# A change to a kernel

A Trainium2 kernel in raw Bass. Each change is traced through the code before it is run; then its result is given, and at the end why.

## The inputs

From the reference program:

~~~python
D_MODEL = 2048
BATCH = 1
SEQ = 256
DEPTH = 1
CHUNK = 64
N_META = 16
LEFT_PAD = CHUNK - N_META
Q_BLOCK = 128
MLA_HEADS = 16
Q_LORA = 512
KV_LORA = 512
QK_NOPE = 128
QK_ROPE = 64
V_HEAD = 128
MLA_WIDTH = MLA_HEADS * V_HEAD
MLA_SCALE = (QK_NOPE + QK_ROPE) ** -0.5
RET_HEADS = 8
RET_DK = 256
RET_DV = 256
RET_WIDTH = RET_HEADS * RET_DV
ROPE_BASE = 10000.0
IN_SIZES = (Q_LORA, KV_LORA, QK_ROPE, RET_HEADS * RET_DK, RET_HEADS * RET_DK, RET_WIDTH, RET_WIDTH, D_MODEL, D_MODEL)
IN_WIDTH = sum(IN_SIZES)
N_GROUPS = 4
EXPERTS_PER_GROUP = 8
N_EXPERTS = N_GROUPS * EXPERTS_PER_GROUP
TOP_K = 2
D_FF_EXPERT = 512
MOE_BLOCK = 128
ALPHA = (2.0 * DEPTH) ** 0.25
BETA = (8.0 * DEPTH) ** -0.25
LN_EPS = 1e-5
kernel_name = 'hybrid_mla_retention_hmoe_deepnorm'
_drawn_inputs = setup_inputs
def setup_inputs(seed: int = 0) -> dict:
    key = jax.random.key(seed)
    ks = jax.random.split(key, 24)
    f32 = jnp.float32
    def nrm(k, shape, scale):
        return jax.random.normal(k, shape, f32) * scale
    return {
        'x': nrm(ks[0], (BATCH, SEQ, D_MODEL), 1.0),
        'meta': nrm(ks[1], (N_META, D_MODEL), 1.0),
        'ln_in_g': 1.0 + nrm(ks[2], (D_MODEL,), 0.02),
        'ln_in_b': nrm(ks[3], (D_MODEL,), 0.02),
        'w_in': nrm(ks[4], (DEPTH, D_MODEL, IN_WIDTH), D_MODEL ** -0.5),
        'w_uq': nrm(ks[5], (DEPTH, Q_LORA, MLA_HEADS * (QK_NOPE + QK_ROPE)), Q_LORA ** -0.5),
        'w_ukv': nrm(ks[6], (DEPTH, KV_LORA, MLA_HEADS * (QK_NOPE + V_HEAD)), KV_LORA ** -0.5),
        'cq_g': 1.0 + nrm(ks[7], (DEPTH, Q_LORA), 0.02),
        'ckv_g': 1.0 + nrm(ks[8], (DEPTH, KV_LORA), 0.02),
        'ret_gn_g': 1.0 + nrm(ks[9], (DEPTH, RET_WIDTH), 0.02),
        'w_pa': nrm(ks[10], (DEPTH, MLA_WIDTH, D_MODEL), BETA * MLA_WIDTH ** -0.5),
        'w_pb': nrm(ks[11], (DEPTH, RET_WIDTH, D_MODEL), BETA * RET_WIDTH ** -0.5),
        'w_out': nrm(ks[12], (DEPTH, D_MODEL, D_MODEL), BETA * D_MODEL ** -0.5),
        'ln1_g': 1.0 + nrm(ks[13], (DEPTH, D_MODEL), 0.02),
        'ln1_b': nrm(ks[14], (DEPTH, D_MODEL), 0.02),
        'w_group': nrm(ks[15], (DEPTH, D_MODEL, N_GROUPS), D_MODEL ** -0.5),
        'b_group': nrm(ks[16], (DEPTH, N_GROUPS), 0.01),
        'w_expert': nrm(ks[17], (DEPTH, D_MODEL, N_EXPERTS), D_MODEL ** -0.5),
        'b_expert': nrm(ks[18], (DEPTH, N_EXPERTS), 0.01),
        'w1': nrm(ks[19], (DEPTH, N_EXPERTS, D_MODEL, D_FF_EXPERT), D_MODEL ** -0.5),
        'w3': nrm(ks[20], (DEPTH, N_EXPERTS, D_MODEL, D_FF_EXPERT), D_MODEL ** -0.5),
        'w2': nrm(ks[21], (DEPTH, N_EXPERTS, D_FF_EXPERT, D_MODEL), BETA * D_FF_EXPERT ** -0.5),
        'ln2_g': 1.0 + nrm(ks[22], (DEPTH, D_MODEL), 0.02),
        'ln2_b': nrm(ks[23], (DEPTH, D_MODEL), 0.02),
    }
def setup_inputs(seed=0):
    import zlib
    import numpy as np
    out = dict(_drawn_inputs(seed))
    spreads = {}
    factors = {'w_uq': 2.671,
     'cq_g': 8.0,
     'ckv_g': 8.0,
     'ret_gn_g': 32.166,
     'b_expert': 16.603,
     'ln2_g': 22.495,
     'ln2_b': 22.981,
     'b_group': 40.806}
    for name, (base, spread) in spreads.items():
        noise = np.random.default_rng([zlib.crc32(name.encode()), seed]).standard_normal(out[name].shape)
        drawn = base * np.exp(spread * noise) if base else spread * noise
        out[name] = __import__('jax').numpy.asarray(drawn.astype(out[name].dtype))
    for name, factor in factors.items():
        out[name] = (out[name] * factor).astype(out[name].dtype)
    return out
~~~

## The kernel

This version passes the check below. Parts that the changes do not touch are left out, as marked.

~~~python
from contextlib import ExitStack
import concourse.bass as bass
from concourse import mybir
F32 = mybir.dt.float32
F32R = mybir.dt.float32r
I32 = mybir.dt.int32
U32 = mybir.dt.uint32
ALU = mybir.AluOpType
ACT = mybir.ActivationFunctionType
AXX = mybir.AxisListType.X
P = 128
D_MODEL = 2048
KD = D_MODEL // P
N_META = 16
SEQ = 256
TT = SEQ // P
# ... lines 17 to 32 left out
N_GROUPS, PER_GROUP = 4, 8
N_EXP = N_GROUPS * PER_GROUP
FF = 512
KF = FF // P
SLOTS = 64
# ... lines 38 to 42 left out
HELD = 4
# ... lines 44 to 46 left out
N_KV = N_KR + 1
N_Q = N_KV + MLA_PAIRS
# ... lines 49 to 54 left out
def need(eng, sem, value):
    if not isinstance(value, int) or value > 0:
        eng.wait_ge(sem, value)
class Chain:
    def __init__(self, eng, sem):
        self.eng, self.sem, self.count, self.shift = eng, sem, 0, 0
# ... lines 61 to 69 left out
def moe_trunk(nc, ins, out):
# ... lines 71 to 73 left out
    def place(name, shape, at, dtype=F32):
        size = 4
        for s in shape[1:]:
            size *= s
        assert base + at + size <= end, (name, base + at + size, end)
        return nc.alloc_sbuf_tensor_at(name, shape, dtype, offset=base + at)
    def sem(name):
        return ctx.enter_context(nc.semaphore(name))
    with ctx:
# ... lines 83 to 135 left out
        K0 = 204800
# ... lines 137 to 163 left out
        ps = ctx.enter_context(nc.psum_tensor("ps", [P, 8, 512], F32))
# ... lines 165 to 235 left out
        def rows(w, u, c0, width=512):
            return w[512 * u:512 * (u + 1), bass.ds(c0, width)].rearrange("(k p) n -> p k n", p=P)
        def unit_view(t, slot, width=512):
            return t[:, slot, 0:4 * width].rearrange("p (k n) -> p k n", k=4)
        CONSTS = [(lng[:, :], ins["ln_in_g"]), (lnb[:, :], ins["ln_in_b"]), (ones[:, :], ins["ones"])]
        LATE = [(cg[:, 0, :], ins["cq_g"]), (cg[:, 1, :], ins["ckv_g"]), (rot[:, :], ins["rot"]),
# ... lines 242 to 248 stand in the diff
        OUTSIDE = 4 * SCRATCH_ROWS
        RING_AT = (32768, 49152, 0, 16384, 114688, 163840)
        raw2 = [place(f"raw2_{i}", [P, 2, U], at) for i, at in enumerate(RING_AT)]
        wl2 = [place(f"wl2_{i}", [P, 2, U], at, F32R) for i, at in enumerate(RING_AT)]
        wh2 = place("wh2", [P, HELD, U], 65536, F32R)
        xs = place("xs", [P, TT, KD, P], 98304)
        xg = place("xg", [P, 2, KD, 2, 2 * SLOTS], 131072, F32R)
        yt = place("yt", [P, KD, SEQ], 115712)
        hx = place("hx", [P, KF, 2 * SLOTS], 180224, F32R)
# ... lines 258 to 260 left out
        wr = place("wr", [P, KD, N_GROUPS + N_EXP], 199680)
        g1t = place("g1t", [P, KD], 201984)
        b1t = place("b1t", [P, KD], 202048)
        lgt = place("lgt", [N_GROUPS + N_EXP, SEQ], 199680)
        gwr = place("gwr", [P, KD, N_GROUPS + N_EXP], 202112)
        wsum = place("wsum", [P, 2, N_GROUPS + N_EXP], 204416)
        wsumb = place("wsumb", [P, 2, N_GROUPS + N_EXP], K0 + 3968)
        lraw = place("lraw", [P, TT, N_GROUPS + N_EXP], K0 + 4256)
# ... lines 269 to 273 left out
        ln2g = place("ln2g", [P, D_MODEL], RING_AT[2])
        ln2b = place("ln2b", [P, D_MODEL], RING_AT[2] + 8192)
# ... lines 276 to 285 stand in the diff
        wt = place("wt", [P, TT, N_EXP], M0 + 10048)
        asg = place("asg", [P, TT, N_EXP], M0 + 10304)
        lg = place("lg", [P, TT, N_GROUPS + N_EXP], M0 + 10560)
        r1 = place("r1", [P, TT, N_EXP], M0 + 10848)
        r2 = place("r2", [P, TT, N_EXP], M0 + 11104)
        oh1 = place("oh1", [P, TT, N_EXP], M0 + 11360)
        rs = place("rs", [P, 24], M0 + 11616)
        oh2 = place("oh2", [P, TT, N_EXP], K0 + 4736)
        ohg = place("ohg", [P, TT, N_GROUPS], K0 + 4992)
        eg = place("eg", [P, TT, N_GROUPS], K0 + 5056)
        ex = place("ex", [P, TT, 2], K0 + 5120)
        gmask = place("gmask", [P, TT, N_GROUPS], K0 + 4608)
        hx2 = place("hx2", [P, KF, 2 * SLOTS], M0 + 10048, F32R)
        slots2 = place("slots2", [P, 2 * SLOTS], K0 + 2560)
        before = place("before", [P, P], K0 + 3072)
        fold = place("fold", [P, SLOTS], K0 + 3584)
        order = place("order", [P, N_EXP], K0 + 3840)
        brt = place("brt", [P, N_GROUPS + N_EXP], K0 + 7616)
# ... lines 304 to 321 left out
        s_lgt = sem("s_lgt")
        s_lgc = sem("s_lgc")
# ... lines 324 to 328 left out
        s_mxr = sem("s_mxr")
# ... lines 330 to 332 left out
        s_wh2 = sem("s_wh2")
        s_wl2 = sem("s_wl2")
        s_used2 = sem("s_used2")
        s_ac = sem("s_ac")
        s_bc = sem("s_bc")
# ... lines 338 to 344 stand in the diff
        s_hxl = sem("s_hxl")
        s_pg = sem("s_pg")
        s_gt = sem("s_gt")
        s_xg = sem("s_xg")
        s_xgl = sem("s_xgl")
# ... lines 350 to 357 left out
        s_stc = sem("s_stc")
# ... lines 359 to 369 left out
        s_mean = sem("s_mean")
        s_sq2 = sem("s_sq2")
# ... lines 372 to 384 stand in the diff
            return raw2[x % RING2 // 2][:, x % 2, :]
        def wl_of(turn, x):
# ... lines 387 to 391 left out
        def body(first):
            return [*range(4), *range(4, 20)] if first else [*range(-4, 20)]
# ... lines 394 to 402 stand in the diff
        def sync_experts(sp):
            def load(turn, x, to, src):
# ... lines 405 to 411 left out
                elif n < 10:
                    sp.wait_ge(s_lgt, 1)
                else:
                    sp.wait_ge(s_xs, TT)
                sp.dma_start(to, src).then_inc(s_raw2[x % RING2 // LOAD2], 16)
            def up(turn, x, w, e):
                v = w[bass.ds(e, 1), :, :].rearrange("a (p k) n -> p (a k) n", p=P)
                for u in (0, 2):
                    to = raw2[(x + u) % RING2 // 2]
                    load(turn, x + u, to[:, :, :].rearrange("p s (k n) -> p (s k) n", k=4), v[:, 4 * u:4 * u + 8, :])
            def down(turn, x, e):
                v = w2[bass.ds(e, 1), :, :].rearrange("a (p c) n -> p (a c) n", p=P)
                for c in (0, 2):
                    load(turn, x + c, raw2[(x + c) % RING2 // 2][:, :, :], v[:, c:c + 2, :])
            def pair(turn, p, first=False, last=False):
# ... lines 427 to 431 left out
                if last:
# ... lines 433 to 437 left out
            def one_round(turn, rounds):
# ... lines 439 to 443 left out
                sp.wait_ge(s_all, rounds)
# ... lines 445 to 459 left out
            sp.dma_start(ln2g[:, :], ins["ln2_g"].broadcast_to([P, D_MODEL])).then_inc(s_ln2, 16)
            sp.dma_start(ln2b[:, :], ins["ln2_b"].broadcast_to([P, D_MODEL])).then_inc(s_ln2b, 16)
# ... lines 462 to 467 left out
        def stage_constants(pool):
            pool.wait_ge(s_m, 9)
            for dst, src in ((ln1g[:, :], ins["ln1_g"].broadcast_to([P, D_MODEL])),
# ... lines 471 to 474 left out
                             (brt[:, N_GROUPS:], ins["b_expert"].broadcast_to([P, N_EXP])),
                             (slots2[:, :], ins["slots"]), (before[:, :], ins["before"]),
# ... lines 477 to 483 left out
        def pool_experts(pool):
            def scatter(filled, par):
                pool.wait_ge(s_h1, TT)
                pool.wait_ge(s_ye[par], filled)
                pool.indirect_dma_start(yscr[:, :], bass.IndirectOffsetOnAxis(dest[0:SLOTS, par:par + 1], 0),
# ... lines 489 to 495 left out
            def rows_there(rounds):
                for par in range(2):
                    pool.wait_ge(s_scat[par], 16 * PAIRS * rounds - 16)
                if not isinstance(rounds, int):
                    pool.wait_ge(s_used2, 24 * PAIRS * rounds - 4)
# ... lines 501 to 509 left out
        def scalar_experts(act):
            def hi(turn, x):
# ... lines 512 to 518 stand in the diff
                nc.scalar.activation(wh2[:, x % HELD, :], raw_of(turn, x), ACT.Copy).then_inc(s_wh2, 1)
            def gathered(g, par, q, bank=None):
                act.wait_ge(s_gt, GQ * g + q + 1)
                nc.scalar.activation(xg[:, par, 4 * q:4 * q + 4, :, 0:SLOTS],
                                     ps[:, bank or 7 - q % 2, :].rearrange("p (k a s) -> p k a s", k=4, a=2),
                                     ACT.Copy).then_inc(s_xg, 1)
            def copy_up(turn, x, j, v):
                done(act, turn, x)
                need(act, s_hm, j)
                nc.scalar.activation(ab[:, v, :].rearrange("q (c p) -> q c p", c=KF),
                                     ps[:, v, :].rearrange("q (p c) -> q c p", c=KF),
# ... lines 530 to 536 stand in the diff
                r = own_rows(par)
                nc.scalar.activation(yall[r, :].rearrange("p (b c) -> p b c", b=4), ps[r, 2:6, :],
                                     ACT.Copy, scale=wsc[r, par:par + 1]).then_inc(s_yc, 1)
            def last_outputs(turn):
                for c in range(2):
                    b = LAST_BANK[2 * c]
                    if c == 0:
                        done(act, turn, 23)
                        need(act, s_scat[1], 16 * turn)
                    h = slice(D_MODEL // 2 * c, D_MODEL // 2 * (c + 1))
                    r = own_rows(1)
                    nc.scalar.activation(yall[r, h].rearrange("p (b c) -> p b c", b=2), ps[r, b:b + 2, :],
                                         ACT.Copy, scale=wsc[r, 1:2]).then_inc((s_yh, s_yc)[c], 1)
            def pair(turn, par, first=False, early=None, last=False, rounds=None):
                for x in body(first):
                    k = step(x, first)
                    if k == 11:
# ... lines 554 to 563 stand in the diff
                        sigmoid(2 * turn - 1)
                    if k == 3:
                        copy_up(turn, x, 2 * turn, 0)
                    if k == 7 and not first:
                        outputs(turn, x, 2 * turn - 1, 1, turn - 1)
                    if k == 12 and not early:
                        sigmoid(2 * turn)
                    if k == 15:
                        copy_up(turn, x, 2 * turn + 1, 0)
                    if k == (23 if last else 19):
# ... lines 574 to 579 stand in the diff
                    if k in (1, 10) and last:
                        nc.scalar.activation(xn[:, k % 2, :].rearrange("q (p k) -> q k p", k=KD),
                                             xs[:, k % 2, :, :], ACT.Copy).then_inc(s_own, 1)
                    for q in range(GQ):
                        if k == (G_FIRST if first else G_AT)[q] and not last:
                            gathered(turn + 1, 1 - par, q)
            def one_round(turn, rounds, early=None):
                if not early:
                    for q in range(GQ):
                        gathered(turn, 0, q)
                    for x in range(HELD):
                        hi(turn, x)
                pair(turn, 0, first=True, early=early)
# ... lines 593 to 597 left out
                pair(turn + PAIRS - 1, 1, last=True, rounds=rounds)
                last_outputs(turn + PAIRS - 1)
            def weights_exp():
                for n in range(2):
# ... lines 602 to 608 stand in the diff
                                     ACT.Copy).then_inc(s_xs, 1)
            hi(0, 3)
            for q in range(GQ):
                if q == 2:
                    hi(0, 4)
                gathered(0, 0, q, FIRST_BANK[q])
            one_round(0, 1, early=weights_exp)
            act.wait_ge(s_nx, 1)
            more = act.value_load(nxi[0:1, 0:1], min_val=0, max_val=ROUNDS - 1)
            with act.If(more > 0):
                with act.Fori(0, more) as r:
# ... lines 620 to 625 left out
        def vector_experts(dve, own):
# ... lines 627 to 641 left out
            def gathered_rest(g, par, q, bank=None):
                dve.wait_ge(s_xg, GQ * g + q + 1)
                k = slice(4 * q, 4 * q + 4)
                nc.vector.tensor_tensor(xg[:, par, k, :, SLOTS:2 * SLOTS],
                                        ps[:, bank or 7 - q % 2, :].rearrange("p (k a s) -> p k a s", k=4, a=2),
                                        xg[:, par, k, :, 0:SLOTS].bitcast(F32), ALU.subtract).then_inc(s_xgl, 1)
            def lo(turn, x):
                if whole(turn, x):
                    return
                dve.wait_ge(s_wh2, split_units(turn, x) + 1)
                nc.vector.tensor_tensor(wl_of(turn, x), raw_of(turn, x), wh2[:, x % HELD, :].bitcast(F32),
                                        ALU.subtract).then_inc(s_wl2, 1)
            for t in range(TT):
                stream(t)
            def b3(v, n):
                return v.unsqueeze(2).broadcast_to([P, TT, n])
            def first_max(values, n, oh, tmp, top):
                own.after(nc.vector.tensor_reduce(top, values, AXX, ALU.max))
                own.after(nc.vector.tensor_tensor(tmp, values, b3(top, n), ALU.is_ge))
                own.after(nc.vector.scalar_tensor_tensor(tmp, tmp, -64.0, order[:, 0:n].unsqueeze(1).broadcast_to([P, TT, n]),
                                                         ALU.mult, ALU.add))
                own.after(nc.vector.tensor_reduce(top, tmp, AXX, ALU.min))
                own.after(nc.vector.tensor_tensor(oh, tmp, b3(top, n), ALU.is_equal))
            G, E = N_GROUPS, N_EXP
# ... lines 666 to 677 left out
            own.after(nc.vector.tensor_tensor(r1[:, :, 0:G], gl, brt[:, 0:G].unsqueeze(1).broadcast_to([P, TT, G]), ALU.add))
            first_max(r1[:, :, 0:G], G, ohg[:, :, :], r2[:, :, 0:G], rs[:, 0:2])
            own.after(nc.vector.tensor_scalar(gmask[:, :, :], ohg[:, :, :], -1.0, 1e30, ALU.add, ALU.mult))
            own.after(nc.vector.tensor_tensor(r1[:, :, :], el, brt[:, G:G + E].unsqueeze(1).broadcast_to([P, TT, E]), ALU.add))
            r14 = r1[:, :, :].rearrange("p t (g e) -> p t g e", g=G)
            own.after(nc.vector.tensor_tensor(r14, r14, gmask[:, :, :].unsqueeze(3).broadcast_to([P, TT, G, PER_GROUP]), ALU.add))
            first_max(r1[:, :, :], E, oh1[:, :, :], r2[:, :, :], rs[:, 8:10])
            own.after(nc.vector.scalar_tensor_tensor(r1[:, :, :], oh1[:, :, :], -4e30, r1[:, :, :], ALU.mult, ALU.add))
            first_max(r1[:, :, :], E, oh2[:, :, :], r2[:, :, :], rs[:, 8:10])
            routed.extend(range(begun + 1, own.count))
            nc.vector.tensor_tensor(asg[:, :, :], oh1[:, :, :], oh2[:, :, :], ALU.add).then_inc(s_asg, 1)
            dve.wait_ge(s_asg, 1)
            own.after(nc.vector.tensor_scalar(r1[:, :, :], asg[:, :, :], -1000.0, 1000.0, ALU.mult, ALU.add))
            dve.wait_ge(s_rank, 1)
# ... lines 692 to 712 stand in the diff
                dve.wait_ge(s_mxr, 1)
                for k, oh in enumerate((oh1, oh2)):
                    own.after(nc.vector.tensor_tensor(r2[:, :, :], oh[:, :, :], el, ALU.mult))
                    own.after(nc.vector.tensor_reduce(rs[:, 10 + 2 * k:12 + 2 * k], r2[:, :, :], AXX, ALU.add))
                own.after(nc.vector.tensor_tensor(rs[:, 14:16], rs[:, 10:12], rs[:, 12:14], ALU.max))
                nc.vector.tensor_tensor(ex[:, :, 0], rs[:, 10:12], rs[:, 14:16], ALU.subtract)
                nc.vector.tensor_tensor(ex[:, :, 1], rs[:, 12:14], rs[:, 14:16], ALU.subtract).then_inc(s_r1, 1)
            def combine_weights():
                dve.wait_ge(s_mxt, 1)
                own.after(nc.vector.tensor_reduce(nxf[:, 0:1], ps[0:1, 5, 0:P], AXX, ALU.max))
                own.after(nc.vector.tensor_scalar(nxf[:, 1:2], nxf[:, 0:1], float(SLOTS), None, ALU.is_gt))
                own.after(nc.vector.scalar_tensor_tensor(nxf[:, 2:3], nxf[:, 0:1], float(2 * SLOTS), nxf[:, 1:2], ALU.is_gt, ALU.add))
                own.after(nc.vector.scalar_tensor_tensor(nxf[:, 3:4], nxf[:, 0:1], float(3 * SLOTS), nxf[:, 2:3], ALU.is_gt, ALU.add))
                nc.vector.tensor_copy(nxi[:, 0:1], nxf[:, 3:4]).then_inc(s_nx, 1)
                dve.wait_ge(s_r2, 2)
                own.after(nc.vector.tensor_reduce(rs[:, 4:6], eg[:, :, :], AXX, ALU.add))
                own.after(nc.vector.tensor_tensor(r2[:, :, 0:G], eg[:, :, :], ohg[:, :, :], ALU.mult))
                own.after(nc.vector.tensor_reduce(rs[:, 6:8], r2[:, :, 0:G], AXX, ALU.add))
                own.after(nc.vector.reciprocal(rs[:, 4:6], rs[:, 4:6]))
                own.after(nc.vector.tensor_tensor(rs[:, 6:8], rs[:, 6:8], rs[:, 4:6], ALU.mult))
                own.after(nc.vector.tensor_tensor(rs[:, 16:18], ex[:, :, 0], ex[:, :, 1], ALU.add))
                own.after(nc.vector.reciprocal(rs[:, 16:18], rs[:, 16:18]))
                own.after(nc.vector.tensor_tensor(rs[:, 16:18], rs[:, 16:18], rs[:, 6:8], ALU.mult))
                own.after(nc.vector.tensor_tensor(ex[:, :, :], ex[:, :, :], b3(rs[:, 16:18], 2), ALU.mult))
                own.after(nc.vector.tensor_tensor(wt[:, :, :], oh1[:, :, :], ex[:, :, 0:1].broadcast_to([P, TT, E]), ALU.mult))
                own.after(nc.vector.tensor_tensor(r2[:, :, :], oh2[:, :, :], ex[:, :, 1:2].broadcast_to([P, TT, E]), ALU.mult))
                own.after(nc.vector.tensor_tensor(wd[:, :, :, 0], wt[:, :, :], r2[:, :, :], ALU.add))
                dve.wait_ge(s_tok, 1)
                own.after(nc.vector.scalar_tensor_tensor(wd[:, :, :, 1], oh2[:, :, :], float(SEQ),
                                                         tokm[:, :].unsqueeze(2).broadcast_to([P, TT, E]),
                                                         ALU.mult, ALU.add))
# ... lines 744 to 770 stand in the diff
            def choices(t, rounds):
                for r in range(2):
                    dve.wait_ge(s_y[2 * t + r], 16 * rounds)
                nc.vector.tensor_tensor(acc[:, t, :], acc[:, t, :], yrow[:, t, 1, :], ALU.add).then_inc(s_yy, 1)
            def last_rest(turn, rounds):
                for c in range(2):
                    dve.wait_ge((s_yh, s_yc)[c], (rounds, 2 * turn + 2)[c])
# ... lines 778 to 788 left out
            def pair(turn, p, par, first=False, early=None, last=False):
                for x in body(first):
                    k = step(x, first)
# ... lines 792 to 822 stand in the diff
                        lo(turn, x)
                pair(turn, 0, 0, first=True, early=early)
                if early:
# ... lines 826 to 830 left out
                pair(turn + PAIRS - 1, PAIRS - 1, 1, last=True)
                choices(0, rounds)
                last_rest(turn + PAIRS - 1, rounds)
                choices(1, rounds)
                return more if early else None
            more = one_round(0, 1, early=(exponents, combine_weights))
            with dve.If(more > 0):
                with dve.Fori(0, more) as r:
                    nc.vector.tensor_scalar_add(rk_[:, :, :], rk_[:, :, :], -float(SLOTS)).then_inc(s_next, 1)
# ... lines 840 to 883 left out
        def tensor_experts(pe, turn_stream, logits):
            for j in range(4):
                turn_stream(j)
            def keep_warm(count, bank=4):
                for _ in range(count):
                    nc.tensor.matmul(ps[:, bank, 0:P], ones[:, :], ident[:, :], start=True, stop=True, skip_group_check=True)
# ... lines 890 to 892 left out
            pe.wait_ge(s_lgc, 1)
            for t in range(TT):
                m = nc.tensor.transpose(ps[:, 1, (N_GROUPS + N_EXP) * t:(N_GROUPS + N_EXP) * (t + 1)],
                                        lgt[:, P * t:P * (t + 1)], ident[0:N_GROUPS + N_EXP, 0:N_GROUPS + N_EXP])
# ... lines 897 to 900 left out
                keep_warm(1)
            pe.wait_ge(s_asg, 1)
# ... lines 903 to 918 stand in the diff
                raw = whole(turn, x)
                if raw:
# ... lines 921 to 924 left out
                for i, (o, s, c) in enumerate(pairs_):
# ... lines 926 to 929 left out
                    else:
                        nc.tensor.matmul(o, s, wh2[:, x % HELD, c:c + 512], start=st, stop=False, skip_group_check=True)
# ... lines 932 to 934 left out
            def up(turn, x, u, v, par, a):
                o = ps[:, v, :]
# ... lines 937 to 943 stand in the diff
                for s, v in waits:
                    need(pe, s, v)
                for v in range(2):
                    for f in range(KF):
                        c = SLOTS * (4 * v + f)
# ... lines 949 to 955 stand in the diff
                for x in body(first):
                    k = step(x, first)
                    j = 2 * turn
                    if early and k < 4:
                        pe.wait_ge(s_xgl, k + 1)
                    elif k == 0:
                        pe.wait_ge(s_xgl, GQ * turn + GQ)
                    if k == 0:
                        need(pe, s_ac, j)
                    if early and k == 8:
                        pe.wait_ge(s_mxr, 1)
                        nc.tensor.transpose(ps[0:1, 5, 0:P], rs[:, 18:19], ident[:, :]).then_inc(s_mxt, 1)
                    if k == 16 and early:
# ... lines 969 to 972 left out
                    if k == 8:
                        need(pe, s_bc, j)
                    if k == 12:
                        pe.wait_ge(s_ac, j + 1)
                    if k == (20 if last else 16):
                        pe.wait_ge(s_hxl, j + 1)
                        need(pe, s_ye[1], turn)
                    if k == (16 if last else 20):
# ... lines 981 to 984 left out
                    elif k < 8 or (20 <= k if last else 16 <= k < 20):
# ... lines 986 to 988 left out
                    elif k < 16:
                        up(turn, x, u, 0, par, 1)
# ... lines 991 to 1014 stand in the diff
                                     start=True, stop=False, skip_group_check=True)
            def last_pair_back(t):
                for c in range(4):
                    nc.tensor.matmul(ps[:, FINAL_BANK[t][c], :], selt[:, P * t:P * (t + 1)], yall[:, 512 * c:512 * (c + 1)],
                                     start=False, stop=True, skip_group_check=True).then_inc(s_cmb, 1)
# ... lines 1020 to 1026 stand in the diff
                    pair(turn + 2 * i, 0)
                    pair(turn + 2 * i + 1, 1)
                pair(turn + PAIRS - 2, 0)
                pair(turn + PAIRS - 1, 1, last=True, rounds=rounds)
                last = turn + PAIRS - 1
                pe.wait_ge(s_hxl, 2 * last + 2)
                pe.wait_ge(s_hp, 2 * last + 2)
                for c in range(KF):
                    down(last, 20 + c, c, LAST_BANK, hx2)
                pe.wait_ge(s_ye[0], last + 1)
                pe.wait_ge(s_own, 2 * rounds)
                stream_back(0)
                pe.wait_ge(s_ye[1], last + 1)
                last_pair_back(0)
                stream_back(1)
                last_pair_back(1)
            keep_warm(4, 0)
# ... lines 1044 to 1050 stand in the diff
                with pe.Fori(0, more) as r:
                    pe.wait_ge(s_yy, TT * (r + 1))
                    one_round(PAIRS * (r + 1), r + 2)
# ... lines 1054 to 1060 left out
        def _(sp):
            def load(n, turn, dst, src):
                need(sp, s_wused, n - RING1 + 1 + 4 * turn if n >= RING1 or not isinstance(turn, int) or turn else 0)
# ... lines 1064 to 1078 left out
            need(sp, s_wused, N_KR - RING1 + 1)
# ... lines 1080 to 1085 left out
            for g in range(MLA_PAIRS):
# ... lines 1087 to 1091 left out
                for to, at, width in ((0, 0, head), (head + ROPE, head, NOPE), (head, head + NOPE, ROPE)):
                    sp.dma_start(dst[:, :, to:to + width], src[:, :, at:at + width]).then_inc(s_raw[n % RING1], 16)
# ... lines 1094 to 1103 left out
            with sp.Fori(1, 4 + 1) as i:
# ... lines 1105 to 1107 left out
                sp.dma_start(yscr[bass.ds(P * i - P, P), :].rearrange("p (b c) -> p b c", c=4 * SLOTS),
                             zeros[:, :].unsqueeze(1).broadcast_to([P, KD // 2, 4 * SLOTS])).then_inc(s_zs, 16)
            sp.wait_ge(s_wused, N_GB + 28)
            sp.wait_ge(s_gst, 16)
            for j in range(4):
                c = slice(512 * j, 512 * (j + 1))
                sp.dma_start(xr[:, :, c], ins["x"][0, :, c].rearrange("(t p) n -> p t n", p=P)).then_inc(s_rx[j], 16)
                for v in range(2):
                    sp.dma_start(gr[:, v, c], gscr[v:v + 1, c].broadcast_to([P, 512])).then_inc(s_rx[j], 16)
# ... lines 1117 to 1119 left out
        def _(act):
            def hi(n, turn=0):
                landed = 16 * (n // RING1 + 1 + turn + more_loads(n))
                act.wait_ge(s_raw[n % RING1], landed)
                need(act, s_wused, n - RING1 + 1 + 4 * turn if n >= RING1 else 0)
                c = 4 * unit_width(n)
                nc.scalar.activation(wh[:, n % RING1, 0:c], raw1[:, n % RING1, 0:c], ACT.Copy).then_inc(s_wh, 1)
# ... lines 1127 to 1131 left out
            def latents(j, last):
                act.wait_ge(s_wused, last + 1)
# ... lines 1134 to 1141 left out
            def latent_hi(j, count):
                act.wait_ge(s_cn, KR * count)
                c = LAT_C0[j]
                nc.scalar.activation((cqh, ckh)[j][:, :, c:LT], csq[:, j, :, c:LT], ACT.Copy).then_inc(s_ch, 1)
            def key_copy(g):
                act.wait_ge(s_wused, N_KV + g + 1)
                b = 4 * (g % 2)
                nc.scalar.activation(kn[:, 2 * g:2 * g + 2, :], ps[:, b:b + 2, 0:LT], ACT.Copy).then_inc(s_kc, 1)
            def query_copy(g):
                act.wait_ge(s_wused, N_Q + g + 1)
                b = 2 * (g % 4)
                nc.scalar.activation(qro[:, 2 * g + 1, :], ps[:, b + 1, 0:SEQ], ACT.Copy).then_inc(s_qc, 1)
                nc.scalar.activation(qn[:, 2 * g:2 * g + 2, :], ps[:, b, :].rearrange("p (a q) -> p a q", a=2),
                                     ACT.Copy).then_inc(s_qc, 1)
# ... lines 1156 to 1163 left out
            def transposed(h):
# ... lines 1165 to 1167 left out
                nc.scalar.activation(ptm[0:2 * N_META, h % 2, :], ps[0:2 * N_META, 6 + h % 2, SEQ:2 * SEQ],
                                     ACT.Copy).then_inc(s_ptc, 1)
            def sigmoid_a(c):
                act.wait_ge(s_wused, N_GA + 4 * (c + 1))
                b = 2 * (c % 2)
                nc.scalar.activation(mrg[:, :, 512 * c:512 * (c + 1)], ps[:, b:b + 2, :], ACT.Sigmoid).then_inc(s_g, 1)
# ... lines 1174 to 1180 left out
            nc.scalar.activation(grow[:, :], ps[0:2 * KD, 7, 0:P], ACT.Copy).then_inc(s_gc0, 1)
            for c in range(2):
# ... lines 1183 to 1185 left out
                nc.scalar.activation(wh[:, 0, U // 2 * c:U // 2 * (c + 1)], raw1[:, 0, U // 2 * c:U // 2 * (c + 1)],
                                     ACT.Copy).then_inc((s_wh0, s_wh)[c], 1)
# ... lines 1188 to 1196 left out
            for n in range(N_GA):
# ... lines 1198 to 1203 left out
                if n == N_KV:
                    act.wait_ge(s_wused, N_KR + 1)
                    nc.scalar.activation(krt[:, :], ps[:, 4, 0:LT], ACT.Copy).then_inc(s_krc, 1)
# ... lines 1207 to 1233 left out
            def values(g, x):
                act.wait_ge(s_task, 10 * g + x + 1)
                if x < 2:
                    nc.scalar.activation(vn[:, x, :], ps[:, 6 + x, :], ACT.Copy).then_inc(s_vn, 1)
                else:
                    nc.scalar.activation(vnm[0:N_META, :], ps[0:N_META, 6, :], ACT.Copy).then_inc(s_vn, 1)
            def ret_gate(g):
                act.wait_ge(s_wused, N_RET + 16 * (g + 1))
                nc.scalar.activation(sil[:, :, :], ps[:, 0:2, :], ACT.Sigmoid).then_inc(s_sig, 1)
            def retention(turn, first=False):
                for k in range(16):
                    hi(N_RET + k + 2, 4 * turn)
                    if k == 12:
                        act.wait_ge(s_wused, N_RET + 12 + 16 * turn)
                        act.wait_ge(s_rqr, turn + 1)
                        nc.scalar.activation(vt[:, :, :], ps[:, 2:6, 0:LT], ACT.Copy).then_inc(s_vt, 1)
# ... lines 1250 to 1253 left out
            def gates(turn, first=False):
                for k in range(8):
# ... lines 1256 to 1258 left out
                    hi(N_GB + k + 2, 2 * turn)
                    if k == 4:
                        act.wait_ge(s_wused, N_GB + 4 + 8 * turn)
                        act.wait_ge(s_m, 4 + turn + 1)
                        nc.scalar.activation(gate[:, :, :], ps[:, 4:6, :], ACT.Sigmoid).then_inc(s_g, 1)
# ... lines 1264 to 1269 left out
            for b in range(KD):
                act.wait_ge(s_mt, b + 1)
                nc.scalar.activation(oth[:, b, :], ps[:, b % 8, 0:SEQ], ACT.Copy).then_inc(s_mth, 1)
            def turned(j):
                act.wait_ge(s_yt, j + 1)
                act.wait_ge(s_rd, 4)
                nc.scalar.activation(yt[:, 4 * j:4 * j + 4, :],
                                     ps[:, 2 * j:2 * j + 2, :].rearrange("p b (k q) -> p (b k) q", k=2),
                                     ACT.Copy).then_inc(s_ytc, 1)
            for k in range(14):
# ... lines 1280 to 1287 stand in the diff
            own = Chain(dve, s_dve)
            def lo(n, turn=0):
                dve.wait_ge(s_wh, n + 1 + 4 * turn)
                c = 4 * unit_width(n)
                nc.vector.tensor_tensor(wl[:, n % RING1, 0:c], raw1[:, n % RING1, 0:c],
                                        wh[:, n % RING1, 0:c].bitcast(F32), ALU.subtract).then_inc(s_wl, 1)
# ... lines 1294 to 1479 left out
            def scores(g, x):
# ... lines 1481 to 1487 left out
                else:
                    nc.vector.tensor_tensor(stm[0:N_META, :, :], ps[0:N_META, 7, :].rearrange("p (a q) -> p a q", a=2),
                                            decay_m[:, bass.ds(2 * g, 2), :], ALU.mult).then_inc(s_std, 1)
# ... lines 1491 to 1643 left out
        def _(pe):
# ... lines 1645 to 1738 left out
            def values(g):
                n, bank = N_KV + g, 4 * (g % 2) + 2
# ... lines 1741 to 1759 left out
            def queries(g):
                n, bank = N_Q + g, 2 * (g % 4)
# ... lines 1762 to 1869 left out
            def ret_values(g, x):
                r, c0, bank = ((P, X0, 6), (P, X1, 7), (N_META, 0, 6))[x]
# ... lines 1872 to 1969 left out
            def logits(j):
# ... lines 1971 to 1974 left out
                if j == 3:
                    m.then_inc(s_lgt, 1)
            for j in range(4):
                bank = 2 * j
# ... lines 1979 to 1999 left out
def tables(np):
# ... lines 2001 to 2033 left out
    out["slots"] = np.tile(np.concatenate([slot, slot])[None], (P, 1))
# ... lines 2035 to 2057 left out
~~~

## The check

Each version is built for the chip and then run in the instruction-level simulator with its race detector on. The run must end, and the outputs must be finite and agree with the reference within bounds. A version can fail by a data race, a semaphore race, a deadlock, NaN or inf, wrong values, a read of memory that it has not written, or a refusal by the build. The simulator fills memory that was never written with NaN and refuses most reads of bytes that still belong to an earlier tile. The race detector takes semaphore waits and drains, with what follows from them, as order. Queue order serves between TensorE's matmuls and transposes, except in the row-tile case below; on another engine it does not order a compute instruction's write after an earlier compute instruction's read, whatever the distance. It also counts as data races, when nothing orders them, two engines on one PSUM bank and 32-partition quadrant, reads included; two matmuls from different row tiles of one tiling mode into one bank and quadrant; and two Pool instructions in which different Q7 cores both read or both write the same 16 partitions, the cores being counted from each operand's start partition. A wait on an engine's compute instruction covers its earlier compute instructions. Most reads of SBUF or PSUM bytes last written under another tensor's name are refused, padding included.

## Change 1, to the kernel above

~~~diff
--- before.py
+++ after.py
@@ -242,7 +242,7 @@
                 (cos_a[:, :], ins["cos_a"]), (sin_a[:, :], ins["sin_a"]), (cos_b[:, :], ins["cos_b"]),
                 (sin_b[:, :], ins["sin_b"]), (gng[:, :], ins["ret_gn_g"])]
         N_CONST, N_LATE = len(CONSTS), len(LATE)
-        XR = (1, 7, 13, 19)
+        XR = (10, 22)
         X_SPLIT = [sum(y not in XR for y in range(x)) for x in range(25)]
         PAIRS = N_EXP // 2
         SCRATCH_ROWS = 2 * SEQ
@@ -276,10 +276,9 @@
         M0 = 183296
         ab = place("ab", [P, 2, FF], M0)
         sg = place("sg", [P, 4 * SLOTS], M0 + 4096)
-        hv = place("hv", [P, KF, SLOTS], M0 + 5120)
+        hv = place("hv", [P, KF, SLOTS], K0 + 1536)
         zeros = place("zeros", [P, 4 * SLOTS], 182272)
-        pg = place("pg", [P, TT, 2 * SLOTS], M0 + 5120 + 1024)
-        pd = place("pd", [P, TT, 2, 2 * SLOTS], M0 + 7168)
+        pd = place("pd", [P, 2, TT, 2, 2 * SLOTS], M0 + 5120)
         wdc = place("wdc", [P, TT, 2, 2], M0 + 9216)
         wd = place("wd", [P, TT, N_EXP, 2], M0 + 9248)
         rk_ = place("rk_", [P, TT, N_EXP + 2], M0 + 9760)
@@ -338,7 +337,6 @@
         s_pd = sem("s_pd")
         s_hm = sem("s_hm")
         s_sg = sem("s_sg")
-        s_ha = sem("s_ha")
         s_hb = sem("s_hb")
         s_hp = sem("s_hp")
         s_hxh = sem("s_hxh")
@@ -372,13 +370,13 @@
         s_res = sem("s_res")
         w1, w3, w2 = ins["w1"][0], ins["w3"][0], ins["w2"][0]
         def split_units(turn, x):
-            return (24 - len(XR)) * (turn + x // 24) + X_SPLIT[x % 24] - 1
+            return (24 - len(XR)) * (turn + x // 24) + X_SPLIT[x % 24]
         def own_rows(par):
             return slice(SLOTS * par, SLOTS * (par + 1))
         def other_rows(par):
             return slice(SLOTS * (1 - par), SLOTS * (2 - par))
         def whole(turn, x):
-            return x % 24 in XR or (isinstance(turn, int) and 24 * turn + x == 0)
+            return x % 24 in XR
         def unit_no(turn, x):
             return 24 * turn + x if isinstance(turn, int) else None
         def raw_of(turn, x):
@@ -394,9 +392,9 @@
         def step(x, first):
             return x if first and x < 4 else x + 4
         GQ = 4
-        G_AT = (4, 8, 16, 20)
+        G_AT = (4, 8, 15, 17)
         FIRST_BANK = (7, 6, 5, 4)
-        G_FIRST = (8, 10, 16, 20)
+        G_FIRST = (8, 10, 16, 18)
         LAST_BANK = (0, 1, 6, 7)
         FINAL_BANK = ((2, 3, 4, 5), LAST_BANK)
         routed = []
@@ -512,7 +510,7 @@
                 if whole(turn, x):
                     return
                 landed2(act, turn, x)
-                if isinstance(turn, int) and 24 * turn + x <= HELD:
+                if isinstance(turn, int) and 24 * turn + x < HELD:
                     act.wait_ge(s_wused, N_UNITS)
                 else:
                     done(act, turn, x - HELD)
@@ -530,7 +528,10 @@
                                      ACT.Copy).then_inc((s_ac, s_bc)[v], 1)
             def sigmoid(j):
                 act.wait_ge(s_hm, j + 1)
-                nc.scalar.activation(sg[:, :], ps[:, 6, 0:4 * SLOTS], ACT.Sigmoid).then_inc(s_sg, 1)
+                nc.scalar.activation(sg[:, :], ps[:, 6, 0:4 * SLOTS], ACT.Silu).then_inc(s_sg, 1)
+            def hidden_hi(j, to=hx):
+                act.wait_ge(s_hp, j + 1)
+                nc.scalar.activation(to[:, :, 0:SLOTS], hv[:, :, :], ACT.Copy).then_inc(s_hxh, 1)
             def outputs(turn, x, j, par, before_):
                 done(act, turn, x)
                 need(act, s_scat[par], 16 * before_)
@@ -554,10 +555,14 @@
                         copy_up(turn, x, 2 * turn, 1)
                     if k == (19 if last else 23):
                         copy_up(turn, x, 2 * turn + 1, 1)
-                    if x + HELD != HELD or not early:
-                        hi(turn, x + HELD)
+                    hi(turn, x + HELD)
                     if k == 14 and early:
                         sigmoid(2 * turn)
+                        hidden_hi(2 * turn)
+                    if k == 1 and not first:
+                        hidden_hi(2 * turn - 1)
+                    if k == 13 and not early:
+                        hidden_hi(2 * turn)
                     if k == 9 and early:
                         early()
                     if k == 0 and not first:
@@ -574,6 +579,7 @@
                         outputs(turn, x, 2 * turn, 0, turn)
                     if k == 20 and last:
                         sigmoid(2 * turn + 1)
+                        hidden_hi(2 * turn + 1, hx2)
                     if k == 10 and last:
                         act.wait_ge(s_st, rounds)
                         nc.scalar.activation(selt[:, :], ps[:, 7, 0:SEQ], ACT.Copy, scale=1.0 / ALPHA).then_inc(s_stc, 1)
@@ -602,7 +608,10 @@
                     act.wait_ge(s_r1, n + 1)
                     dst = eg if n == 0 else ex
                     nc.scalar.activation(dst[:, :, :], dst[:, :, :], ACT.Exp).then_inc(s_r2, 1)
-            hi(0, 2)
+            for x in range(3):
+                hi(0, x)
+            act.wait_ge(s_lgt, 1)
+            nc.scalar.activation(lgt[:, :], ps[0:N_GROUPS + N_EXP, 0, 0:SEQ], ACT.Copy).then_inc(s_lgc, 1)
             for t in range(TT):
                 act.wait_ge(s_h1, t + 1)
                 nc.scalar.activation(xs[:, t, :, :], mrg[:, t, :].rearrange("q (p k) -> q k p", k=KD),
@@ -692,21 +701,17 @@
             pr = ps[:, 6:8, 0:E]
             own.after(nc.vector.tensor_tensor(rk_[:, :, 0:E], pr, r1[:, :, :], ALU.add))
             own.after(nc.vector.tensor_scalar_add(rk_[:, :, E:E + 2], rk_[:, :, 0:2], -float(SLOTS)))
-            def gather_matrix(g, col):
-                need(dve, s_gt, GQ * g)
-                slots = slots2[:, :].rearrange("p (a s) -> p a s", a=2).unsqueeze(1).broadcast_to([P, TT, 2, SLOTS])
-                ranks = rk_[:, :, bass.ds(col, 2)].unsqueeze(3).broadcast_to([P, TT, 2, SLOTS])
-                nc.vector.tensor_tensor(pg[:, :, :].rearrange("p t (a s) -> p t a s", a=2), slots, ranks,
-                                        ALU.is_equal).then_inc(s_pg, 1)
-            gather_matrix(0, 0)
+            def gather_matrix(g, col, par):
+                need(dve, s_hm, 2 * (g - 1) if not isinstance(g, int) or g else 0)
+                slots = slots2[:, :].unsqueeze(1).unsqueeze(1).broadcast_to([P, TT, 2, 2 * SLOTS])
+                ranks = rk_[:, :, bass.ds(col, 2)].unsqueeze(3).broadcast_to([P, TT, 2, 2 * SLOTS])
+                nc.vector.tensor_tensor(pd[:, par, :, :, :], slots, ranks, ALU.is_equal).then_inc(s_pg, 1)
+            gather_matrix(0, 0, 0)
             own.after(nc.vector.scalar_tensor_tensor(r2[:, :, :], rk_[:, :, 0:E], 1.0, asg[:, :, :], ALU.add, ALU.mult))
-            for q in range(2):
+            nc.vector.tensor_reduce(rs[:, 18:19], r2[:, :, :].rearrange("p t e -> p (t e)"), AXX, ALU.max).then_inc(s_mxr, 1)
+            for q in range(GQ):
+                lo(0, q)
                 gathered_rest(0, 0, q, FIRST_BANK[q])
-            nc.vector.tensor_reduce(rs[:, 18:19], r2[:, :, :].rearrange("p t e -> p (t e)"), AXX, ALU.max).then_inc(s_mxr, 1)
-            lo(0, 2)
-            for q in range(2, GQ):
-                gathered_rest(0, 0, q, FIRST_BANK[q])
-            lo(0, 3)
             def exponents():
                 own.after(nc.vector.tensor_reduce(rs[:, 2:4], gl, AXX, ALU.max))
                 nc.vector.tensor_tensor(eg[:, :, :], gl, b3(rs[:, 2:4], G), ALU.subtract).then_inc(s_r1, 1)
@@ -744,27 +749,16 @@
                 own.after(nc.vector.memset(beyond[:, :], float(OUTSIDE)))
             def select(turn, p):
                 need(dve, s_hm, 2 * turn)
-                slots = slots2[:, :].unsqueeze(1).unsqueeze(1).broadcast_to([P, TT, 2, 2 * SLOTS])
-                ranks = rk_[:, :, bass.ds(2 * p, 2)].unsqueeze(3).broadcast_to([P, TT, 2, 2 * SLOTS])
-                nc.vector.tensor_tensor(pd[:, :, :, :], slots, ranks, ALU.is_equal)
                 nc.vector.tensor_copy(wdc[:, :, :, :], wd[:, :, bass.ds(2 * p, 2), :]).then_inc(s_pd, 1)
-            def hidden(j, par, before_):
-                product(j, par, before_)
-                hidden_split(j)
             def product(j, par, before_):
                 dve.wait_ge(s_sg, j + 1)
-                a = ps[:, 6, 0:4 * SLOTS].rearrange("p (f s) -> p f s", f=KF)
                 b = ps[:, 6, 4 * SLOTS:8 * SLOTS].rearrange("p (f s) -> p f s", f=KF)
-                nc.vector.tensor_tensor(hv[:, :, :], a, sg[:, :].rearrange("p (f s) -> p f s", f=KF),
-                                        ALU.mult).then_inc(s_ha, 1)
                 need(dve, s_scat[par], 16 * before_)
                 nc.vector.tensor_copy(wsc[:, par:par + 1], ps[:, 7, 0:1])
                 nc.vector.tensor_tensor(dest[:, par:par + 1], ps[:, 7, 1:2], beyond[:, :], ALU.add)
-                dve.wait_ge(s_ha, j + 1)
-                nc.vector.tensor_tensor(hv[:, :, :], hv[:, :, :], b, ALU.mult).then_inc(s_hp, 1)
+                nc.vector.tensor_tensor(hv[:, :, :], b, sg[:, :].rearrange("p (f s) -> p f s", f=KF),
+                                        ALU.mult).then_inc(s_hp, 1)
             def hidden_split(j, to=hx):
-                dve.wait_ge(s_hp, j + 1)
-                nc.vector.tensor_scalar_mul(to[:, :, 0:SLOTS], hv[:, :, :], 1.0).then_inc(s_hxh, 1)
                 dve.wait_ge(s_hxh, j + 1)
                 nc.vector.tensor_tensor(to[:, :, SLOTS:2 * SLOTS], hv[:, :, :], to[:, :, 0:SLOTS].bitcast(F32),
                                         ALU.subtract).then_inc(s_hxl, 1)
@@ -792,31 +786,36 @@
                     if k == (11 if first else 5):
                         select(turn, p)
                     if k == 2 and first:
-                        gather_matrix(turn + 1, 2 * p + 2)
+                        gather_matrix(turn + 1, 2 * p + 2, 1 - par)
                     if k == 20 and last:
                         product(2 * turn + 1, 1, turn)
                         hidden_split(2 * turn + 1, hx2)
                     if k == 13 and early:
-                        hidden(2 * turn, 0, turn)
+                        product(2 * turn, 0, turn)
+                        hidden_split(2 * turn)
                     lo(turn, x + HELD)
                     if k in (3, 10) and early:
                         early[k == 10]()
                     if k == 0 and not first:
-                        hidden(2 * turn - 1, 1, turn - 1)
+                        product(2 * turn - 1, 1, turn - 1)
+                    if k == 1 and not first:
+                        hidden_split(2 * turn - 1)
+                    if k == 13 and not early:
+                        hidden_split(2 * turn)
                     if k == 1 and not first and not last:
-                        gather_matrix(turn + 1, 2 * p + 2)
+                        gather_matrix(turn + 1, 2 * p + 2, 1 - par)
                     for q in range(GQ):
                         if k == (G_FIRST if first else G_AT)[q] and not last:
                             gathered_rest(turn + 1, 1 - par, q)
                     if k == 7 and not first:
                         output_rest(2 * turn - 1, 1)
                     if k == 12 and not early:
-                        hidden(2 * turn, 0, turn)
+                        product(2 * turn, 0, turn)
                     if k == (23 if last else 19):
                         output_rest(2 * turn, 0)
             def one_round(turn, rounds, early=None):
                 if not early:
-                    gather_matrix(turn, 0)
+                    gather_matrix(turn, 0, 0)
                     for q in range(GQ):
                         gathered_rest(turn, 0, q)
                     for x in range(HELD):
@@ -903,16 +902,16 @@
             nc.tensor.matmul(ps[:, 6, 0:N_EXP], before[:, :], asg[:, 0, :], start=True, stop=True)
             nc.tensor.matmul(ps[:, 7, 0:N_EXP], ones[:, :], asg[:, 0, :], start=True, stop=False)
             nc.tensor.matmul(ps[:, 7, 0:N_EXP], before[:, :], asg[:, 1, :], start=False, stop=True).then_inc(s_rank, 1)
-            def gather(g, q, *waits):
+            def gather(g, q, par, *waits):
                 pe.wait_ge(s_pg, g + 1)
                 for s, v in waits:
                     need(pe, s, v)
                 need(pe, s_xgl, GQ * g + max(q - 1, 0))
-                gather_blocks(q, 7 - q % 2)
-            def gather_blocks(q, bank):
+                gather_blocks(q, 7 - q % 2, par)
+            def gather_blocks(q, bank, par):
                 for b in range(4):
                     for t in range(TT):
-                        m = nc.tensor.matmul(ps[:, bank, P * b:P * (b + 1)], xs[:, t, 4 * q + b, :], pg[:, t, :],
+                        m = nc.tensor.matmul(ps[:, bank, P * b:P * (b + 1)], xs[:, t, 4 * q + b, :], pd[:, par, t, :, 0:SLOTS],
                                              start=t == 0, stop=t == 1, skip_group_check=True)
                 m.then_inc(s_gt, 1)
             def unit(turn, x, pairs_, start, stop):
@@ -937,7 +936,7 @@
                 unit(turn, x, [(o, xg[:, par, 4 * u + k, a, :], 512 * k) for k in range(4)], u == 0, u == 3)
             def down(turn, x, c, banks=(2, 3, 4, 5), of=hx):
                 unit(turn, x, [(ps[:, banks[nb], :], of[:, c, :], 512 * nb) for nb in range(4)], c == 0, c == 3)
-            def mix(turn, j, a, *waits):
+            def mix(turn, j, a, par, *waits):
                 pe.wait_ge(s_ac, j + 1)
                 pe.wait_ge(s_bc, j + 1)
                 pe.wait_ge(s_pd, turn + 1)
@@ -949,7 +948,7 @@
                         nc.tensor.matmul(ps[:, 6, c:c + SLOTS], ab[:, v, P * f:P * (f + 1)], fold[:, :],
                                          start=True, stop=True, skip_group_check=True)
                 for t in range(TT):
-                    m = nc.tensor.matmul(ps[:, 7, 0:2], pd[:, t, a, :], wdc[:, t, a, :], start=t == 0, stop=t == 1,
+                    m = nc.tensor.matmul(ps[:, 7, 0:2], pd[:, par, t, a, :], wdc[:, t, a, :], start=t == 0, stop=t == 1,
                                          skip_group_check=True)
                 m.then_inc(s_hm, 1)
             def pair(turn, par, first=False, early=False, last=False, rounds=None):
@@ -991,24 +990,24 @@
                     else:
                         up(turn, x, u, 1, par, 1)
                     if early and k < 2:
-                        gather_blocks(2 + k, FIRST_BANK[2 + k])
+                        gather_blocks(2 + k, FIRST_BANK[2 + k], 0)
                     if k == 0 and not first:
-                        mix(turn - 1, j - 1, 1)
+                        mix(turn - 1, j - 1, 1, 1 - par)
                     if k == (14 if early else 12):
-                        mix(turn, j, 0, *([(s_hp, j), (s_stc, rounds)] if last else [(s_xgl, GQ * (turn + 1) + 2)]))
+                        mix(turn, j, 0, par, *([(s_hp, j), (s_stc, rounds)] if last else [(s_xgl, GQ * (turn + 1) + 2)]))
                     if k == 20 and last:
-                        mix(turn, j + 1, 1, (s_hp, j + 1))
+                        mix(turn, j + 1, 1, par, (s_hp, j + 1))
                     if k == 8 and last:
                         pe.wait_ge(s_pd, turn + 1)
                         pe.wait_ge(s_hp, j)
                         for t in range(TT):
                             m = nc.tensor.transpose(ps[:, 7, P * t:P * (t + 1)],
-                                                    pd[:, t, :, :].rearrange("p a s -> p (a s)")[:, SLOTS:3 * SLOTS],
+                                                    pd[:, par, t, :, :].rearrange("p a s -> p (a s)")[:, SLOTS:3 * SLOTS],
                                                     ident[:, :])
                         m.then_inc(s_st, 1)
                     for q in range(GQ):
                         if k == (G_FIRST if first else G_AT)[q] and not last:
-                            gather(turn + 1, q, (s_hp, j if q < 2 else j + 1))
+                            gather(turn + 1, q, 1 - par, (s_hp, j if q < 2 else j + 1))
             def stream_back(t):
                 for c in range(4):
                     nc.tensor.matmul(ps[:, FINAL_BANK[t][c], :], ident[:, :], xn[:, t, 512 * c:512 * (c + 1)],
@@ -1020,7 +1019,7 @@
             def one_round(turn, rounds, early=False):
                 if not early:
                     for q in range(GQ):
-                        gather(turn, q)
+                        gather(turn, q, 0)
                 pair(turn, 0, first=True, early=early)
                 pair(turn + 1, 1)
                 with pe.Fori(1, PAIRS // 2 - 1) as i:
@@ -1044,7 +1043,7 @@
             pe.wait_ge(s_pg, 1)
             pe.wait_ge(s_xs, TT)
             for q in range(2):
-                gather_blocks(q, FIRST_BANK[q])
+                gather_blocks(q, FIRST_BANK[q], 0)
             one_round(0, 1, early=True)
             more = pe.value_load(nxi[0:1, 0:1], min_val=0, max_val=ROUNDS - 1)
             with pe.If(more > 0):
@@ -1280,8 +1279,6 @@
                 hi(N_OUT + k + 2)
             for j in range(4):
                 turned(j)
-            act.wait_ge(s_lgt, 1)
-            nc.scalar.activation(lgt[:, :], ps[0:N_GROUPS + N_EXP, 0, 0:SEQ], ACT.Copy).then_inc(s_lgc, 1)
             scalar_experts(act)
         @block.vector
         def _(dve):
~~~

### Trace

1. The diff, hunk by hunk.
   - `XR` goes from four raw units to (10, 22).
   - `hv` moves to K0+1536. `pg` is dropped. `pd` gains a parity dimension at M0+5120.
   - `s_ha` is dropped.
   - `split_units` loses its -1, and `whole` loses its unit-0 case.
   - `G_AT` and `G_FIRST` change their last entries.
   - `hi` takes its `s_wused` branch only for 24*turn+x < HELD.
   - `sigmoid` uses Silu. New `hidden_hi` on ScalarE writes hx[0:SLOTS] and increments `s_hxh`.
   - ScalarE `pair` calls `hi(turn, x + HELD)` unconditionally and adds `hidden_hi` at k = 1, 13, 14 and 20.
   - The ScalarE prologue becomes hi(0,0..2) followed by the `lgt` copy, which leaves its old place before `scalar_experts`.
   - VectorE: `gather_matrix` writes `pd[:, par]`, the prologue runs `lo(0,q)` with `gathered_rest`, `select` only copies `wdc`, and `product` and `hidden_split` are reshaped.
   - TensorE: `gather`, `mix` and the last transposes index `pd` by parity.

2. Space. `pd` is 2*2*2*128*4 = 4096 bytes, M0+5120 to M0+9216, and ends where `wdc` begins. `hv` is 4*64*4 = 1024 bytes, K0+1536 to K0+2560, where `slots2` begins. The other tenants around K0+1536 are in lines left out.

3. Does the gather still read the same values? `pg[t,a,s]` compared the slot row with rank a. `pd[:, par, t, :, 0:SLOTS]` is 2x64 = 128 moving columns from the first copy of the slot row, which is the same matrix. Matching shapes settle it.

4. Can `pd[1-par]` be overwritten while `mix` still reads it? `gather_matrix(g)` needs `s_hm` >= 2*(g-1).
   - For g=1 that is 0, and pd[1] has no earlier reader.
   - For g=5 it needs 8, which is raised by mix(3, 7, 1, ...) at k=0 of turn 4, the last reader of pd[1].
   - For g=16 it needs 30, raised by the a=1 mix of turn 14.
   - For g=17 it needs 32, raised by the k=20 mix of turn 15, behind the k=8 transposes of pd[1] in TensorE order.

5. `hv` reuse. ScalarE `hidden_hi(j)` stands before `sigmoid(j+1)`, and `product(j+1)` waits for `s_sg`, so that read is covered. VectorE's own read in `hidden_split(j)` increments `s_hxl`. For even j, TensorE waits for it at k=16 (20 on the last pair), before the mix that raises `s_hm` for `sigmoid(j+1)`. The wait for odd j is in left-out lines. `sg` is rewritten only after `hidden_hi(j)` has waited for `s_hp` >= j+1, and `product` reads `sg` up to that increment.

6. Banks 6 and 7 with `G_AT` (4,8,15,17). Mix at k=12 waits for `s_xgl` >= 4(turn+1)+2. Gather q=2 at k=15 waits for `s_hp` >= j+1 and `s_xgl` >= 4g+1. Gather q=3 at k=17 waits for 4g+2. The next mix at k=0 stands after `pe.wait_ge(s_xgl, GQ * turn + GQ)`. Every change of reader is waited for.

7. Early pair, k=13/14: can `product(0)` hang? VectorE stops at k=13 (x=9) for `s_sg`, before lo(0,13). It has already issued lo up to unit 12. TensorE needs units only up to 10 before its k=14 mix, and ScalarE's hi(0,14) needs unit 10 done. `sigmoid`, `product`, `hidden_hi` and `hidden_split` then follow in turn. No cycle forms.

8. Unit counts. `hi` and `lo` increment once per split unit, and `split_units(0, x)` is 0,1,2,3,4,5 for x = 0..5. So lo(0,4) waits for `s_wh2` >= 5 and lo(0,5) for >= 6. The question is whether ScalarE calls `hi` exactly once per unit. The prologue after the change gives:
   - hi(0,0), hi(0,1), hi(0,2): `s_wh2` reaches 3.
   - The unchanged line `hi(0, 3)`: 4.
   - The unchanged `if q == 2: hi(0, 4)`, after gathered 0 and 1: 5.
   - gathered 2 and 3, then `one_round(0, 1, early=weights_exp)`.
   - In `pair`, x=0: `hi(turn, x + HELD)` is hi(0,4) again: 6.

   The old guard `if x + HELD != HELD or not early` skipped exactly this second call, and it is gone. The prologue call is outside every hunk. The headers agree: old line 608 is the last of its hunk, and the offset of +9 after it carries unchanged to old line 692, so nothing between was edited. Unit 4 is not in `XR`, so `hi` does not return early.

9. Does the first hi(0,4) already deadlock, now that it takes `done(act, 0, 0)`? TensorE's unit 0 needs `s_xgl` >= 1 and the split of unit 0. VectorE gives these by `lo(0, 0)` and `gathered_rest(0, 0, 0, ...)`, fed by hi(0,0) and gathered 0, both before the wait. TensorE then issues `gather_blocks(2, 5, 0)`, so gathered 2 can proceed. No hang.

10. What meets the second hi(0,4)? It reads `raw_of(0,4)` and writes `wh2[:, 0, :]`. VectorE at x=0 runs `lo(0,4)`: it waits for `s_wh2` >= 5, met by the first call, reads `wh2[:, 0, :]`, and writes `wl_of(0,4)`. `raw2` and `wl2` are both placed at `RING_AT`, so that write lands on the bytes the second call reads. The second call waits only for the landed load and unit 0 done, both already true. VectorE's last tie to ScalarE is `s_xg` = 4 from gathered 3, which stands before the second call. Neither instruction waits for the other: the ScalarE write of `wh2` slot 0 races VectorE's read of it, and the ScalarE read of `raw2` races the `wl2` write.

11. Consequences further on. From here `s_wh2` is one ahead. lo(0,5) waits for 6, which the duplicate supplies, so VectorE may read `wh2[:, 1, :]` while hi(0,5) is still writing it. Most later split units have the same gap. If VectorE came first, the duplicate would read bytes last written under the `wl2` name. ScalarE goes straight from gathered 3 to the duplicate, while VectorE still has `gathered_rest` 3 to do, so the unordered pair is the likelier report.

12. Remaining places. hi(0,0..2) now precedes the `s_lgt` wait. The earlier users of the `wh2` bytes and the first load conditions are in left-out lines. The Trainium skill's "ScalarE: Activation LUTs" page lists `Silu` among the activation functions, so the operand is legal.

13. Weighing. Parity, banks and semaphore order around `pd` and `hv` hold on the printed lines. The duplicated hi(0,4) is certain on every schedule and comes in the first pair, at x=0. The forecast is a data race on `wh2` slot 0 and the unit-4 ring bytes between ScalarE and VectorE.

Verdict before the run: it fails with a data race (chance of passing: 3 in 100).

### Result

The version failed with a data race.

~~~text
RaceCondition: Single-core race (core 0)
WRITE(wh2_135) without proper synchronization with prior op WRITE(wh2_135) which is Activation instruction #377, but this WRITE is only synchronized with Activation instructions through #376.
Prior Instruction I-1875 : ACT Activation wait:S[s_used2]>=1 out=[dt.float32r@wh2_135_set:[[8192, 128], [1, 2048]]] in=[dt.float32@raw2_2_125_set:[[4096, 128], [1, 2048]], 0, 1, 0] func=ActivationFunctionType.Copy  update:S[s_wh2]++1
Current Instruction I-1882 : ACT Activation wait:S[s_used2]>=1 out=[dt.float32r@wh2_135_set:[[8192, 128], [1, 2048]]] in=[dt.float32@raw2_2_125_set:[[4096, 128], [1, 2048]], 0, 1, 0] func=ActivationFunctionType.Copy  update:S[s_wh2]++1
~~~

## Trying a fix

Step 8 found it: Activations I-1875 and I-1882 are the prologue's and x=0's `hi(0, 4)`, both `s_used2` >= 1, `raw2_2` to `wh2`. The message pairs their two writes, not ScalarE with VectorE. One call must go; dropping the prologue's keeps the change's uniform `hi(turn, x + HELD)`.

~~~diff
--- before.py
+++ after.py
@@ -619,6 +619,4 @@
             hi(0, 3)
             for q in range(GQ):
-                if q == 2:
-                    hi(0, 4)
                 gathered(0, 0, q, FIRST_BANK[q])
             one_round(0, 1, early=weights_exp)
~~~

Unit 4 is split once, at x=0, so `s_wh2` reaches 5 there and `lo(0, 4)` and `lo(0, 5)` wait for their own copies. Gathered 2 and 3 need only units 0 and 1, whose splits stand earlier, so no cycle appears. The risk left is a second fault behind the first: the tenants near K0+1536, or the wait for odd j before `hv` is rewritten, both in left-out lines. A pass is likely. Chance of passing: 85 in 100.

The patched version passed the check.

The pass confirms that the doubled call was the fault and that no second one lay behind it for the check; the patched version was not run on a chip. The patch cures the fault for the check: each unit outside `XR` is split once. It gives up the prologue's early copy of unit 4, between gathered 1 and 2. Restoring the guard in `pair` was another place to mend. No run tested the other hunks alone.

## Why change 1 failed

The deciding rule is the checker's: ScalarE queue order alone does not order two writes to the same bytes. A genuine next write to a `wh2` slot waits through `done(act, turn, x - HELD)` for the slot's last user, or for a later unit where unit x - HELD is in `XR`; the second call's wait says only that unit 0 is done. Before change 1, the guard `if x + HELD != HELD or not early` left one call.

On a chip. This kernel was not run on a chip.

The trace in hindsight. The forecast of a data race was right, and step 8 decided it by counting `hi` calls.

The reported pair was missed. Step 11, "so the unordered pair is the likelier report", and step 13, "between ScalarE and VectorE", name the wrong partner: the check reported ScalarE against itself. The ScalarE/VectorE overlaps in steps 10 and 11 follow from the printed waits but were not reported. The patched version lacks them and the surplus `s_wh2` increment.

The wait printed in the message confirms step 9's reading of `done`. Step 2 on the neighbours of `hv`, step 5 for odd j and step 12 on the early users rested on left-out lines; the pass leaves no reported fault there.

Step 3 reaches a true result, but its last sentence, "Matching shapes settle it", is not a ground: equal shapes say nothing of the values. The matrix is the same because `slots2` holds the slot row twice, so the first copy compared with each rank gives what `pg` held.

To carry over, for the check. When a change removes a loop's skip condition, look for the earlier call that the skip accounted for and count calls per unit. If one is doubled, test the second write against the first on the same engine as well as against the readers.
